# A change to a kernel

A Trainium2 kernel in raw Bass. Each change is traced through the code before it is run; then its result is given, and at the end why.

## The inputs

From the reference program:

~~~python
D_MODEL = 1024
BATCH = 1
SEQ = 1024
DEPTH = 2
N_A = max(1, DEPTH // 2)
N_B = DEPTH - N_A
D_RNN = 1280
RNN_BLOCKS = 10
RNN_BW = D_RNN // RNN_BLOCKS
CONV_WIDTH = 4
LRU_C = 8.0
N_HEADS = 8
QK_NOPE = 128
QK_ROPE = 64
V_DIM = 128
KV_RANK = 256
Q_RANK = 384
ROPE_THETA = 10000.0
Q_BLOCK = 128
ATTN_SCALE = (QK_NOPE + QK_ROPE) ** -0.5
EPS = 1e-6
DA_HEADS = 8
DA_HEAD_DIM = 64
DA_WIDTH = DA_HEADS * 2 * DA_HEAD_DIM
SSD_WIDTH = D_MODEL
SSD_HEAD_DIM = 64
SSD_HEADS = SSD_WIDTH // SSD_HEAD_DIM
SSD_GROUPS = 2
SSD_STATE = 128
SSD_CONV = 4
SSD_CHUNK = 128
SSD_CONV_DIM = SSD_WIDTH + 2 * SSD_GROUPS * SSD_STATE
SW_HEADS = 16
SW_KV_HEADS = 2
SW_GQ = SW_HEADS // SW_KV_HEADS
SW_HEAD_DIM = 64
SW_WIDTH = SW_HEADS * SW_HEAD_DIM
SW_KV_WIDTH = SW_KV_HEADS * SW_HEAD_DIM
WINDOW = 128
EPS_2 = 1e-5
N_EVEN = (DEPTH + 1) // 2
N_ODD = DEPTH // 2
EVEN_IN = 4 * DA_WIDTH + SSD_WIDTH + SSD_CONV_DIM + SSD_HEADS
ODD_IN = 2 * SW_WIDTH + 2 * SW_KV_WIDTH
def setup_inputs(seed=0):
    out = dict(first_inputs(seed))
    for name, value in second_inputs(seed + 1).items():
        if name != "x":
            out[name + "_2"] = value
    return out
def setup_inputs(seed=0):
    import zlib
    import numpy as np
    out = dict(_drawn_inputs(seed))
    spreads = {}
    factors = {'norm_a': 4.263,
     'b_rg': 8.0,
     'b_ig': 8.0,
     'norm_kv': 8.0,
     'kv_norm': 8.0,
     'norm_b': 8.0,
     'q_norm': 8.0,
     'norm_a_2': 2.871,
     'conv_b_a_2': 3.682,
     'ssd_norm_a_2': 4.879,
     'lambda_q1_a_2': 4.699,
     'lambda_k1_a_2': 8.0,
     'subln_a_2': 8.0,
     'norm_c_2': 8.0,
     'b_in_c_2': 5.678,
     'final_norm_2': 22.661,
     'd_skip_a_2': 7.371,
     'sinks_c_2': 36.39}
    for name, (base, spread) in spreads.items():
        noise = np.random.default_rng([zlib.crc32(name.encode()), seed]).standard_normal(out[name].shape)
        drawn = base * np.exp(spread * noise) if base else spread * noise
        out[name] = __import__('jax').numpy.asarray(drawn.astype(out[name].dtype))
    for name, factor in factors.items():
        out[name] = (out[name] * factor).astype(out[name].dtype)
    return out
~~~

## The kernel

This version passes the check below. Parts that the changes do not touch are left out, as marked.

~~~python
from contextlib import ExitStack
import numpy as np
import concourse.bass as bass
from concourse import mybir
from concourse.alu_op_type import AluOpType as ALU
F32 = mybir.dt.float32
F32R = mybir.dt.float32r
ACT = mybir.ActivationFunctionType
AX = mybir.AxisListType
P = 128
S = 1024
HALF = 512
# ... lines 13 to 15 left out
QG = 2 * P
RNN_TILES = 10
MLA_HEADS, Q_KT, KV_KT = 8, 3, 2
# ... lines 19 to 26 left out
BIG = 1e30
# ... lines 28 to 38 left out
VECS = _at
# ... lines 40 to 45 left out
ROWS = _at
class Core:
# ... lines 48 to 51 left out
    def sem(self, name):
        return self.ctx.enter_context(self.nc.semaphore(name))
    def sems(self, prefix, names):
        s = {n: self.nc.alloc_semaphore(name=f"{prefix}_{n}") for n in names.split()}
        self.stage_sems += s.values()
        return s
# ... lines 58 to 108 left out
class Tile:
    def __init__(self, j0, h, per, i):
        self.slot = (j0 + h) % 2
        self.before = (j0 + h) // 2 + (per // 2) * i
        self.first = isinstance(self.before, int) and self.before == 0
# ... lines 114 to 119 left out
def split_hi(act, k, t, width=DT * P):
    act.wait_ge(k.w_loaded[t.slot], t.before * 16 + 16)
    if not t.first:
        act.wait_ge(k.tile_done[t.slot], t.before)
    act.activation(k.w_hi_sb[:, t.slot, 0:width], k.w_raw[:, t.slot, 0:width],
                   ACT.Copy).then_inc(k.w_hi[t.slot], 1)
# ... lines 126 to 129 left out
def three_passes(pe, out, w_hi, w_lo, x_hi, x_lo, first, last):
    pe.matmul(out, w_hi, x_hi, start=first, stop=False)
    pe.matmul(out, w_hi, x_lo, start=False, stop=False)
    return pe.matmul(out, w_lo, x_hi, start=False, stop=last)
def wait_tile(pe, k, t):
    pe.wait_ge(k.w_lo[t.slot], t.before + 1)
    if not t.first:
        pe.wait_ge(k.acc_free[t.slot], t.before)
def multiply_part(pe, k, t, acc, kt, kts, wk0=0, x0=0):
# ... lines 139 to 143 left out
def multiply(pe, k, t, acc, kts, wk0=0, x0=0, operand=None):
# ... lines 145 to 166 left out
def stats_dve(dve, k, s, b, ss, eps):
    v, sd, r, u = (k.stat[:, n, :] for n in range(4))
    dve.wait_ge(s["ss"], b + 1)
    dve.tensor_scalar(v, ss[:, 0:QT], eps, None, ALU.add).then_inc(s["v"], 1)
    link = Link(dve, s["chain"], 5, b)
    dve.wait_ge(s["sd"], b + 1)
    link(dve.reciprocal(r, sd))
    link(dve.tensor_tensor(u, r, r, ALU.mult))
    link(dve.tensor_tensor(u, u, v, ALU.mult))
    link(dve.tensor_scalar(u, u, -0.5, 1.5, ALU.mult, ALU.add))
    link(dve.tensor_tensor(r, r, u, ALU.mult))
# ... lines 178 to 184 stand in the diff
    tiles = Tile(0, 0, 2, 0), Tile(0, 1, 2, 0)
    sq = e.enter_context(nc.sbuf_tensor("begin_sq", [P, 2, S], F32))
    ahead.free = ((s["rb"], 1),)
    ahead.factor_ready = s["spread"]
    block = Stage()
    def gain(d):
        return k.vec[:, VEC["norm_a"] + d:VEC["norm_a"] + d + 1]
    @block.sync
    def _(sp):
        sp.dma_start(k.w_raw[:, 0, :], k.stream[0]).then_inc(k.w_loaded[0], 16)
        sp.dma_start(k.vec[:, :], vec).then_inc(s["vecs"], 16)
        for d in range(DT):
            sp.dma_start(k.resid[:, d, :], x_t[d]).then_inc(s[f"x{d}"], 16)
            if d == 3:
                sp.dma_start(k.w_raw[:, 1, :], k.stream[1]).then_inc(k.w_loaded[1], 16)
        sp.dma_start(k.ident[:, :], const[:, 0:128]).then_inc(s["ident"], 16)
# ... lines 201 to 215 left out
    def _(act):
        act.wait_ge(s["fill"], 1)
        act.activation(k.small[:, 7:8], k.ones[:, 0:1], ACT.Identity)
        split_hi(act, k, tiles[0])
        act.wait_ge(s["vecs"], 16)
        for d in range(DT):
            act.wait_ge(s[f"x{d}"], 16)
            act.activation(k.xh[:, d, :], k.resid[:, d, :], ACT.Identity, scale=gain(d)).then_inc(s["hi"], 1)
        split_hi(act, k, tiles[1])
        for d in range(DT):
            if d >= 3:
# ... lines 227 to 232 stand in the diff
        act.activation(factor[:, :], rb, ACT.Copy).then_inc(s["spread"], 1)
    @block.vector
    def _(dve):
        dve.memset(k.ones[:, :], 1.0).then_inc(s["fill"], 1)
        for n, width in enumerate((1024, 384, 256, 128, 512)):
            dve.memset(k.inv_col[:, n:n + 1], 1.0 / width).then_inc(s["fill"], 1)
        split_lo(dve, k, tiles[0])
        for d in range(DT):
# ... lines 241 to 262 left out
def scale_weights(dve, k, t, gain, done):
    dve.wait_ge(k.w_loaded[t.slot], t.before * 16 + 16)
    w = k.w_raw[:, t.slot, :].rearrange("p (a c) -> p a c", c=P)
    g = k.vec[:, VEC[gain]:VEC[gain] + DT].unsqueeze(2).to_broadcast([P, DT, P])
    dve.tensor_tensor(w, w, g, ALU.mult).then_inc(done, 1)
class Begun:
    def __init__(self, k, prefix, y0, raw, totals):
        self.k, self.y0, self.raw, self.totals = k, y0, raw, totals
        self.j0, self.split = k.tile, 0
        self.s = k.sems(prefix, " ".join(f"in{n}" for n in range(len(raw))) + " hi lo")
# ... lines 273 to 279 left out
    def high(self, act, d, y=None):
# ... lines 281 to 284 left out
        act.activation(k.xh[:, d, half(0)], y, ACT.Copy).then_inc(self.s["hi"], 1)
# ... lines 286 to 303 left out
def project_halves(k, c, prefix, y0, kts, after, out=None, gain=None, begun=None, own=None):
# ... lines 305 to 308 left out
    tiles = 2 * DT
# ... lines 310 to 312 left out
    ahead = 2 if after != "end" else 0
    double = after == "a2"
    eps = EPS1 if after == "latent" else EPS2
    s = k.sems(prefix, "in0 in1 in2 in3 in4 in5 in6 in7 in8 piece0 piece1 piece_hi piece_lo hi lo one one2 sum sum2 ss v sd "
                       "chain diag rb gg scaled nhi nlo ws stored" + (" quarter late" if after == "end" else ""))
    def sb(name, shape, dt=F32):
        return c.enter_context(nc.sbuf_tensor(prefix + "_" + name, shape, dt))
# ... lines 320 to 338 left out
    def load_rest(sp):
        for q in (2, 3):
            t = tile(q)
            sp.wait_ge(k.w_lo[t.slot], t.before)
            sp.dma_start(k.w_raw[:, t.slot, :], k.stream[row(q)]).then_inc(k.w_loaded[t.slot], 16)
# ... lines 344 to 365 left out
    def row(q):
# ... lines 367 to 385 left out
    def load_piece(sp, q):
        if q >= 2:
            sp.wait_ge(s["piece_lo"], q - 1)
        sp.dma_start(w2[:, q % 2, :], k.stream[row(q) + 1][:, 0:extra * P]).then_inc(s[f"piece{q % 2}"], 16)
    def load_weights(sp, q):
        t = tile(q)
        sp.wait_ge(k.w_lo[t.slot], t.before)
        sp.dma_start(k.w_raw[:, t.slot, :], k.stream[row(q)]).then_inc(k.w_loaded[t.slot], 16)
        if extra and q < tiles:
            load_piece(sp, q)
    def piece_high(act, q):
        act.wait_ge(s[f"piece{q % 2}"], 16 * (q // 2) + 16)
        act.activation(w2h[:, q % 2, :], w2[:, q % 2, :], ACT.Copy).then_inc(s["piece_hi"], 1)
# ... lines 399 to 408 left out
    def operand_high(act, q):
# ... lines 410 to 412 left out
        if gain is None:
            act.activation(high[d][:, half(h)], y, ACT.Copy).then_inc(s["hi"], 1)
        else:
            act.activation(high[d][:, half(h)], y, ACT.Identity,
                           scale=k.vec[:, VEC[gain] + d:VEC[gain] + d + 1]).then_inc(s["hi"], 1)
# ... lines 418 to 602 left out
    def _(act):
# ... lines 604 to 613 left out
        def norm(h, d):
            act.wait_ge(s["scaled"], DT * h + d + 1)
            act.activation(k.xh[:, d, half(h)], tmp[:, d % 4, :], ACT.Copy).then_inc(s["nhi"], 1)
        if "first" in own:
            act.wait_ge(*own["first"])
# ... lines 619 to 666 left out
        if double:
            act.wait_ge(s["rb"], 2)
            act.activation(k.kept[:, :], factors(1, 0), ACT.Copy)
# ... lines 670 to 677 left out
    def _(pool):
        for sem, value in own.get("free", ()):
# ... lines 680 to 696 left out
    def _(dve):
# ... lines 698 to 725 left out
        def scaled(h, d):
# ... lines 727 to 734 left out
            if after == "a2":
                g = gg[:, d:d + 1]
            else:
                name = "norm_c2" if after == "c2" else "final2"
                g = k.vec[:, VEC[name] + d:VEC[name] + d + 1]
# ... lines 740 to 754 left out
        def final():
            for d in range(DT):
                x = k.resid[:, d, half(0)]
                dve.scalar_tensor_tensor(out=x, in0=x, scalar=k.vec[:, VEC["final1"] + d:VEC["final1"] + d + 1],
# ... lines 759 to 764 left out
        if double:
            g1, g2 = (k.vec[:, VEC[n]:VEC[n] + DT] for n in ("final1", "norm_a2"))
            dve.tensor_tensor(gg[:, :], g1, g2, ALU.mult).then_inc(s["gg"], 1)
            dve.wait_ge(s["gg"], 1)
        def quarter_scaled(c, d):
            x = quarter(k.resid[:, d, half(1)], c)
            dve.scalar_tensor_tensor(out=x, in0=x, scalar=k.vec[:, VEC["final2"] + d:VEC["final2"] + d + 1],
# ... lines 772 to 848 left out
    link(dve.scalar_tensor_tensor(out=p, in0=p, scalar=1.0, in1=u, op0=ALU.add, op1=ALU.mult))
    link(dve.tensor_scalar(p, p, 2.0, None, ALU.mult))
    link(dve.scalar_tensor_tensor(out=out, in0=x, scalar=0.0, in1=p, op0=ALU.max, op1=ALU.add))
class Ahead:
    count = 6
    def __init__(self, k, c):
        def sb(name, shape, dt=F32):
            return c.enter_context(k.nc.sbuf_tensor("out_a_" + name, shape, dt))
        self.raw = sb("raw", [P, RNN_TILES - 1, HALF])
# ... lines 858 to 874 stand in the diff
    tg = t
    ahead.last = (y, s["y0"], 1)
    r_w = d.enter_context(nc.sbuf_tensor("rnn_r", [P, 2, 2 * P], F32))
    dw = d.enter_context(nc.sbuf_tensor("rnn_decay", [P, 7, RNN_TILES], F32))
    mask, prod = sb("mask", 2 * QG), sb("prod", 64)
    block = Stage()
    last = RNN_TILES - 1
    gates = (k.aux[:, 0, :], k.aux[:, 1, :])
# ... lines 883 to 886 left out
    def col(name, b):
        return k.vec[:, VEC[name] + b:VEC[name] + b + 1]
# ... lines 889 to 891 left out
    def _(sp):
# ... lines 893 to 900 left out
        def load_gates(b):
            if b >= 2:
                sp.wait_ge(s["rg_done"], b - 1)
# ... lines 904 to 907 left out
        sp.dma_start(k.row[:, :], rows.to_broadcast([P, ROWS])).then_inc(s["row"], 16)
        sp.dma_start(mask[:, :], const[:, 128:640]).then_inc(s["mask"], 16)
        sp.dma_start(k.triu[:, :], const[:, 640:768]).then_inc(s["triu"], 16)
# ... lines 911 to 931 left out
        sp.wait_ge(s["triu"], 16)
        sp.wait_ge(s["stored"], 16 * RNN_TILES)
    @block.tensor
    def _(pe):
        for b in range(RNN_TILES):
# ... lines 937 to 941 left out
            pe.wait_ge(s["taps"], 3 * b + 3)
            pe.wait_ge(s["thi"], b)
# ... lines 944 to 947 left out
            mm.then_inc(s["rg_done"], 1)
            if b < last:
                g = g_tile(b + 1)
                wait_tile(pe, k, g)
                for kt in range(DT):
                    mm = multiply_part(pe, k, g, k.acc[:, g.slot, :], kt, DT)
                    if b == last - 1 and kt == 3:
                        mm.then_inc(s["g_front"], 1)
                mm.then_inc(k.tile_done[g.slot], 1)
    @block.scalar
# ... lines 958 to 964 stand in the diff
                           bias=col("conv_b", b)).then_inc(s["conv"], 1)
        def reset_input(b):
            act.wait_ge(s["rg_done"], b + 1)
            act.activation(thr[:, :], gates[0], ACT.Tanh, scale=0.5, bias=col("b_rg", b)).then_inc(s["thr"], 1)
            if b:
                act.wait_ge(s["scan"], b)
            act.activation(thi[:, :], gates[1], ACT.Tanh, scale=0.5, bias=col("b_ig", b)).then_inc(s["thi"], 1)
        front(0)
        act.wait_ge(s["mag"], 1)
        act.activation(dw[:, 3, :], dw[:, 2, :], ACT.Exp, scale=-1.0).then_inc(s["e"], 1)
        for b in range(RNN_TILES):
# ... lines 976 to 985 left out
            act.activation(tg[:, :], sg[:, :], ACT.Tanh, scale=0.5).then_inc(s["tg"], 1)
# ... lines 987 to 1000 left out
            act.wait_ge(s["thr"], b + 1)
            act.activation(a[:, :], thr[:, :], ACT.Exp, scale=k.decay[:, 0, b:b + 1],
                           bias=k.decay[:, 0, b:b + 1]).then_inc(s["a"], 1)
            act.wait_ge(s["sg"], b + 1)
            act.activation(t[:, :], thr[:, :], ACT.Tanh, scale=k.decay[:, 1, b:b + 1],
                           bias=k.decay[:, 1, b:b + 1]).then_inc(s["t"], 1)
            act.wait_ge(s["a"], b + 1)
            act.activation(a2[:, :], a[:, :], ACT.Square).then_inc(s["a2"], 1)
# ... lines 1009 to 1012 left out
            act.activation(a2[:, :], t[:, :], ACT.Sqrt).then_inc(s["root"], 1)
# ... lines 1014 to 1016 left out
    def _(dve):
        def constants():
            link = Link(dve, s["dlink"])
            minus = dw[:, 0, :]
            link(dve.tensor_scalar(minus, k.vec[:, VEC["lam"]:VEC["lam"] + RNN_TILES], -1.0, None, ALU.mult))
            softplus_front(link, dve, minus, dw[:, 1, :], dw[:, 2, :]).then_inc(s["mag"], 1)
            for name, width in (("b_rg", 10), ("b_ig", 10), ("conv_w2", 48), ("conv_b2", 12)):
                at = slice(VEC[name], VEC[name] + width)
                dve.tensor_scalar(k.vec[:, at], k.vec[:, at], 0.5, None, ALU.mult).then_inc(s["half"], 1)
            dve.tensor_copy(k.ident_r[:, :], k.ident[:, :])
            dve.wait_ge(s["mask"], 16)
            dve.tensor_copy(k.mask_r[:, :], mask[:, :])
# ... lines 1029 to 1032 left out
        def lambda_sums():
            link = Link(dve, s["lam_sum"])
            dve.wait_ge(s["row"], 16)
            for n in range(2):
                a_, b_ = ROW["lq1"] + 128 * n, ROW["lk1"] + 128 * n
                link(dve.tensor_tensor(prod[:, :], k.row[:, a_:a_ + 64], k.row[:, b_:b_ + 64], ALU.mult))
                link(dve.tensor_reduce(k.small[:, n:n + 1], prod[:, :], AX.X, ALU.add))
        def lambda_scale():
            link = Link(dve, s["lam_sum"])
            link.n = 4
            dve.wait_ge(s["lam"], 1)
            link(dve.tensor_tensor(k.small[:, 2:3], k.small[:, 3:4], k.small[:, 4:5], ALU.subtract))
# ... lines 1045 to 1053 stand in the diff
                link(dve.scalar_tensor_tensor(out=conv_x(b), in0=u[:, tap:tap + S], scalar=col("conv_w", 10 * tap + b),
# ... lines 1055 to 1063 stand in the diff
            if b:
                dve.wait_ge(s["y"], b)
            if b == last:
                split_lo(dve, k, g_tile(b + 1))
                for q in range(2):
                    ahead.low(dve, q)
            dve.tensor_tensor(sg[:, :], k.acc[:, g.slot, :], factor[:, :], ALU.mult
                              ).then_inc(k.acc_free[g.slot], 1)
            if b == last:
                for q in (2, 3):
                    ahead.low(dve, q)
            dve.wait_ge(s["tg"], b + 1)
            dve.scalar_tensor_tensor(out=sg[:, :], in0=tg[:, :], scalar=1.0, in1=sg[:, :],
                                     op0=ALU.add, op1=ALU.mult).then_inc(s["sg"], 1)
# ... lines 1078 to 1083 left out
            dve.wait_ge(s["thi"], b + 1)
            dve.scalar_tensor_tensor(out=bi[:, :], in0=thi[:, :], scalar=1.0, in1=conv_x(b),
                                     op0=ALU.add, op1=ALU.mult).then_inc(s["bi"], 1)
# ... lines 1087 to 1089 left out
            dve.wait_ge(s["a2"], b + 1)
            dve.wait_ge(s["t"], b + 1)
            dve.scalar_tensor_tensor(out=t[:, :], in0=a2[:, :], scalar=1.0, in1=t[:, :],
# ... lines 1093 to 1098 left out
            dve.wait_ge(s["bi"], b + 1)
            dve.wait_ge(s["root"], b + 1)
            dve.scalar_tensor_tensor(out=bi[:, :], in0=bi[:, :], scalar=0.5, in1=a2[:, :],
                                     op0=ALU.mult, op1=ALU.mult).then_inc(s["bt"], 1)
            dve.wait_ge(s["bt"], b + 1)
            if b:
                dve.wait_ge(s["stored"], 16 * b)
            dve.tensor_tensor_scan(y[:, :], a[:, :], bi[:, :], 0.0, ALU.mult, ALU.add).then_inc(s["scan"], 1)
            dve.wait_ge(s["scan"], b + 1)
            dve.wait_ge(s["sg"], b + 1)
            dve.scalar_tensor_tensor(out=y[:, :], in0=y[:, :], scalar=0.5, in1=sg[:, :],
# ... lines 1110 to 1112 left out
        def scaled_input(h):
            at = half(h)
            dve.scalar_tensor_tensor(out=bi[:, at], in0=bi[:, at], scalar=0.5, in1=a2[:, at], op0=ALU.mult,
                                     op1=ALU.mult).then_inc(s["bt" if h else "bt0"], 1)
        def gated(h):
            at = half(h)
            dve.scalar_tensor_tensor(out=y[:, at], in0=thr[:, at], scalar=0.5, in1=sg[:, at], op0=ALU.mult,
                                     op1=ALU.mult).then_inc(s["y" if h else "y0"], 1)
        ahead.low(dve, 6)
        dve.wait_ge(s["bi"], last + 1)
        dve.wait_ge(s["root"], last + 1)
        scaled_input(0)
        dve.wait_ge(s["bt0"], 1)
        dve.tensor_tensor_scan(thr[:, half(0)], a[:, half(0)], bi[:, half(0)], 0.0, ALU.mult, ALU.add
# ... lines 1127 to 1129 left out
        dve.wait_ge(s["sg"], last + 1)
# ... lines 1131 to 1135 left out
        dve.wait_ge(s["bt"], last + 1)
        dve.tensor_tensor_scan(thr[:, half(1)], a[:, half(1)], bi[:, half(1)], thr[:, HALF - 1:HALF], ALU.mult, ALU.add
# ... lines 1138 to 1149 left out
def latent_attention(k, tables):
    nc = k.nc
    with ExitStack() as outer:
        krope = outer.enter_context(nc.sbuf_tensor("mla_krope", [P, 2, S], F32R))
        rope = outer.enter_context(nc.sbuf_tensor("mla_rope", [P, S], F32))
# ... lines 1155 to 1157 left out
        with ExitStack() as c:
            heads, begun, own = mla_heads(k, c, ka, kb, rope, ready, kept)
            together(k, inputs, heads, project_halves(k, c, "out_b", 0, DT, "a2", begun=begun, own=own))
# ... lines 1161 to 1164 left out
def mla_inputs(k, c, ka, kb, rope, tables):
# ... lines 1166 to 1170 left out
    s = k.sems("mlai", "table ws ra rot kah kac kbl one sum tanh stored0 stored1 normed free hi lo " + STATS)
    shift = k.shift
    def sb(name, shape):
        return c.enter_context(nc.sbuf_tensor("mlai_" + name, shape, F32))
    ckv, cq = sb("ckv", [P, KV_KT, S]), sb("cq", [P, Q_KT, S])
    sq, sum_q = sb("sq", [P, 2, S]), sb("sum_q", [P, S])
    t12 = c.enter_context(nc.sbuf_tensor("mlai_t12", [64, 2, S], F32))
    tg, g = sb("tg", [P, S]), sb("g", [P, 2, S])
# ... lines 1179 to 1201 left out
    def _(pe):
# ... lines 1203 to 1218 left out
        def part(h, n):
# ... lines 1220 to 1225 left out
            if n < len(places) and h == count - 1:
                mm.then_inc(s["free"], 1)
# ... lines 1228 to 1247 left out
    def _(act):
        for h in range(count):
            t = tile(h)
            if h == count - 2:
                act.wait_ge(s["normed"], len(places))
                for n, d in enumerate(places):
                    act.wait_ge(s["free"], n + 1)
                    act.activation(k.xh[:, d, :], latents[n], ACT.Copy).then_inc(s["hi"], 1)
# ... lines 1256 to 1260 left out
            if h < KV_KT:
                act.activation(ckv[:, h, :], acc(h), ACT.Copy).then_inc(k.acc_free[t.slot], 1)
            elif h == KV_KT:
                act.wait_ge(s["rot"], 1)
                act.activation(ka[0:64, :], t12[:, 0, :], ACT.Copy).then_inc(s["kah"], 1)
                act.activation(ka[64:128, :], t12[:, 0, :], ACT.Copy).then_inc(s["kac"], 1)
            elif h < gate0:
                act.activation(cq[:, h - KV_KT - 1, :], acc(h), ACT.Copy).then_inc(k.acc_free[t.slot], 1)
            else:
                prev = tile(h - 1)
                act.wait_ge(k.acc_free[prev.slot], prev.before + 1)
                act.activation(tg[:, :], acc(h), ACT.Tanh, scale=0.5).then_inc(s["tanh"], 1)
# ... lines 1273 to 1338 left out
MLA_ROWS = {"v": 0, "k": 1, "q": 2, "r": 3}
def load_positional(sp, k, t, row):
    sp.wait_ge(k.w_lo[t.slot], t.before)
    for n, done in ((0, k.positional), (1, k.w_loaded[t.slot])):
        sp.dma_start(k.w_raw[:, t.slot, 0:Q_KT * P].rearrange("p (t c) -> p t c", c=P)[:, :, HD * n:HD * n + HD],
                     k.stream[row + 4 * n].rearrange("p (t c) -> p t c", c=P)[:, 0:Q_KT, 0:HD]).then_inc(done, 16)
def mla_heads(k, c, ka, kb, rope, ready, kept):
# ... lines 1346 to 1348 left out
    tiles = [(name, b) for b in range(MLA_HEADS) for name in (MLA_ORDER if b % 2 == 0 else "vqk")]
    k.tile += len(tiles)
    k.shift += 4 * MLA_HEADS - len(tiles)
    s = k.sems("mlah", "ra rb qah qal qh kh vtr vals gate stored s_full top shifted exp rec p pt pth pv y")
    def sb(name, shape, dt=F32):
        return c.enter_context(nc.sbuf_tensor("mlah_" + name, shape, dt))
# ... lines 1355 to 1369 left out
    first = {"v": k.aux[:, 0, :], "r": k.aux[:, 1, :], "q": k.acc[:, 0, :], "k": k.acc[:, 1, :]}
# ... lines 1371 to 1385 left out
    def _(sp):
        def load(n):
# ... lines 1388 to 1391 left out
            row = 4 * tiles[n][1] + MLA_ROWS[tiles[n][0]] if n < len(tiles) else 4 * MLA_HEADS + n - len(tiles)
            sp.wait_ge(k.w_lo[t.slot], t.before)
            sp.dma_start(k.w_raw[:, t.slot, :], k.stream[row0 + row]).then_inc(k.w_loaded[t.slot], 16)
# ... lines 1395 to 1550 left out
    def _(act):
# ... lines 1552 to 1560 left out
        def evacuate(name, b):
            t, par = tile(name, b), b % 2
            act.wait_ge(k.tile_done[t.slot], t.before + 1)
            if name == "v":
                act.activation(vt[:, :], proj("v", b), ACT.Copy).then_inc(k.acc_free[t.slot], 1)
            elif name == "k":
                act.activation(kh[par], proj("k", b), ACT.Copy).then_inc(s["kh"], 1)
            elif name == "r":
                if b:
                    act.wait_ge(s["rb"], b)
                act.activation(t12[:, 1, :], proj("r", b), ACT.Copy).then_inc(k.acc_free[t.slot], 1)
            else:
                act.activation(qh[par], proj("q", b), ACT.Copy).then_inc(s["qh"], 1)
        def rotated(b):
            act.wait_ge(s["rb"], b + 1)
            act.activation(qa[0:64, b % 2, :], t12[head_rows(b), 0, :], ACT.Copy).then_inc(s["qah"], 1)
        def values(b):
            for j in range(2):
                act.wait_ge(s["vtr"], 2 * b + j + 1)
                act.activation(bank(v, j), slots[j], ACT.Copy).then_inc(s["vals"], 1)
# ... lines 1581 to 1594 left out
        for b in range(MLA_HEADS):
            more = b < last
            for t in range(QT):
# ... lines 1598 to 1609 left out
                for n, at, w in pieces(t):
                    act.wait_ge(s["pt"], PIECES * b + n + 1)
                    act.activation(pth[t // 2 % 2][:, at:at + w, (t % 2) * P:(t % 2 + 1) * P],
                                   slots[at // 4][:, 0:w * P].rearrange("p (n q) -> p n q", q=P),
                                   ACT.Copy).then_inc(s["pth"], 1)
# ... lines 1615 to 1761 left out
def differential_attention(k, d, tables):
# ... lines 1763 to 1766 left out
    s = k.sems("da", "tab_k tab_q kbr qbr qbh kac kbl half freed vtr vals tanh y_out stored sq v sd chain scaled turned "
                     "s_full top shifted exp rec p pt pth pv y")
    def sb(name, shape, dt=F32):
        return d.enter_context(nc.sbuf_tensor("da_" + name, shape, dt))
    o = sb("o", [P, 2, S])
    qa, qb, ka, kb = (sb(n, [P, 2, S], F32R) for n in ("qa", "qb", "ka", "kb"))
    vt, v, both, g = (sb(n, [P, S]) for n in ("vt", "v", "both", "g"))
# ... lines 1774 to 1821 left out
                mm.then_inc(s["half"] if n == 0 else k.tile_done[t.slot], 1)
# ... lines 1823 to 1943 left out
    def _(act):
        def value_half(b, n):
# ... lines 1946 to 1950 left out
            act.activation(bank(vt, n), bank(proj, n), ACT.Copy).then_inc(s["freed"] if n == 0 else k.acc_free[t.slot], 1)
        def queries(b, n, src):
# ... lines 1953 to 1957 left out
            for m in range(2):
                q = bank(src[64 * m:64 * m + 64, :], n)
                act.activation(bank(qa[0:64, m, :], n), q, ACT.Copy)
                act.activation(bank(qb[0:64, m, :], n), q, ACT.Copy).then_inc(s["qbh"], 1)
        def keys(b, n):
# ... lines 1963 to 1967 left out
            for m in range(2):
                kk = first_keys[64 * m:64 * m + 64, :] if not b and not n else bank(proj[64 * m:64 * m + 64, :], n)
                act.activation(bank(ka[0:64, m, :], n), kk, ACT.Copy)
                act.activation(bank(ka[64:128, m, :], n), kk, ACT.Copy).then_inc(s["kac"], 1)
        def values(b):
            if b:
                act.wait_ge(s["pv"], 4 * b)
            for j in range(2):
                act.wait_ge(s["vtr"], 2 * b + j + 1)
                act.activation(bank(v, j), slots[j], ACT.Copy).then_inc(s["vals"], 1)
# ... lines 1978 to 1997 left out
        def output(b, g_):
# ... lines 1999 to 2001 left out
            act.activation(o[:, b % 2, g_ * QG:(g_ + 1) * QG], out_v, ACT.Copy).then_inc(s["y"], 1)
# ... lines 2003 to 2009 left out
        def root(b):
# ... lines 2011 to 2013 left out
        act.activation(vt[:, :], proj, ACT.Copy).then_inc(k.acc_free[v_tile(0).slot], 1)
# ... lines 2015 to 2060 left out
    def _(dve):
# ... lines 2062 to 2127 left out
        first = k.vec[64:128, VEC["slope8"]:VEC["slope8"] + 1]
        dve.tensor_scalar(qb[64:128, 0, :], o[64:128, 0, :], first, None, ALU.mult)
        queries(0, 0, k.acc[:, 1, :])
        dve.tensor_scalar(qb[64:128, 1, :], o[64:128, 0, :], first, None, ALU.mult).then_inc(s["qbr"], 1)
# ... lines 2132 to 2170 left out
def heads_and_ssd(k, tables, kept):
    with ExitStack() as c:
# ... lines 2173 to 2176 left out
        conv = conv_tiles(k, m)
# ... lines 2178 to 2184 left out
class Chunks:
    def __init__(self, k, c):
        nc = k.nc
        self.k, self.shift = k, k.shift
        self.s = k.sems("ssd", "in_x0 in_x1 in_z in_c0 in_c1 tx tz tb cb xs btok tanh zs cbm xdt xdd e1 e2 e g hd h yo st yd y1 y2 "
                               "yy dg sq v sd rms yn turned yt stored in_y0 in_y1 in_y2 in_y3 in_y4 in_y5 in_y6 in_y7 "
                               "yhi ylo first added")
        def sb(name, shape):
            return c.enter_context(nc.sbuf_tensor("ssd_" + name, shape, F32))
# ... lines 2194 to 2215 left out
    def operand_high(self, act, d):
        act.wait_ge(self.s[f"in_y{d}"], 16)
        act.activation(self.k.xh[:, d, :], self.raw[d], ACT.Copy).then_inc(self.s["yhi"], 1)
# ... lines 2219 to 2242 left out
    def x_by_token(self, act, b):
        act.wait_ge(self.s["tx"], b + 1)
        act.wait_ge(self.s["xdt"], b) if b else act.wait_ge(self.s["ylo"], 1)
        act.activation(self.work[:, 0:S], self.px, ACT.Copy).then_inc(self.s["xs"], 1)
    def b_by_token(self, act, b):
# ... lines 2248 to 2250 left out
        act.activation(self.btok[:, :], self.pb[:, 0:QG], ACT.Copy).then_inc(self.s["btok"], 1)
    def causal(self, dve, b):
# ... lines 2253 to 2255 left out
        dve.tensor_tensor(self.cbm[:, :, :], self.pb[:, HALF:HALF + QG].rearrange("p (g l) -> p g l", l=P),
                          self.k.triu[:, :].unsqueeze(1).to_broadcast([P, 2, P]), ALU.mult).then_inc(self.s["cbm"], 1)
# ... lines 2258 to 2275 left out
def conv_tiles(k, m):
# ... lines 2277 to 2279 left out
    s = k.sems("conv", "edge taps tanh y stored")
    u = m.work[:, 0:S + 4]
    xc, tg, y = (m.work[:, n * S + 4:(n + 1) * S + 4] for n in (1, 2, 3))
# ... lines 2283 to 2307 left out
    def _(act):
        def tile(i, h):
# ... lines 2310 to 2314 left out
            act.activation(xc[:, :], k.acc[:, t.slot, :], ACT.Identity,
                           scale=k.vec[:, bass.ds(VEC["conv_w2"] + 36 + b, 1)],
                           bias=k.vec[:, bass.ds(VEC["conv_b2"] + b, 1)]).then_inc(k.acc_free[t.slot], 1)
            if not isinstance(i, int) or h:
                split_hi(act, k, Tile(j0, h + 2, 2, i))
            act.wait_ge(s["taps"], 3 * b + 3)
            act.activation(tg[:, :], xc[:, :], ACT.Tanh).then_inc(s["tanh"], 1)
# ... lines 2322 to 2326 left out
    def _(dve):
# ... lines 2328 to 2342 left out
        dve.memset(u[:, 0:3], 0.0).then_inc(s["edge"], 1)
        dve.wait_ge(s["edge"], 1)
        tiles(dve, tile)
    return block
def step_sizes_and_z(k, m):
# ... lines 2348 to 2351 left out
    s = k.sems("dt", "zero turned link mag e ea neg da cs diff exps csc cst stored stored0 stored1 "
# ... lines 2353 to 2425 left out
    def _(act):
        def tile(i, h):
# ... lines 2428 to 2439 left out
            act.activation(z[:, h, :], k.acc[:, t.slot, :], ACT.Copy).then_inc(k.acc_free[t.slot], 1)
# ... lines 2441 to 2447 left out
        act.activation(a, k.row[:, ROW["a_log"]:ROW["a_log"] + SSD_HEADS], ACT.Exp).then_inc(s["ea"], 1)
# ... lines 2449 to 2489 left out
def ssd_chunks(k, m):
# ... lines 2491 to 2541 left out
    def _(pe):
# ... lines 2543 to 2559 left out
        def project(j, n, kts):
# ... lines 2561 to 2574 left out
            if kts[-1] == DT - 1:
                mm.then_inc(k.tile_done[t.slot] if n else s["first"], 1)
# ... lines 2577 to 2633 left out
    def _(act):
# ... lines 2635 to 2637 left out
        def output(b):
# ... lines 2639 to 2642 left out
            act.activation(yt, pz, ACT.Copy).then_inc(s["yt"], 1)
# ... lines 2644 to 2648 left out
        def root(b):
# ... lines 2650 to 2698 left out
    def _(dve):
        def added(j, n):
# ... lines 2701 to 2704 left out
            else:
                dve.wait_ge(s["first"], j + 1)
# ... lines 2707 to 2782 left out
def window_attention(k, c, d, const):
# ... lines 2784 to 2787 left out
    s = k.sems("sw", "table sinks kah kac kal kbc vtr vhi vals qah qal slope graw tanh gate s_full top "
                     "sinkd exp sum rec p pt pth ptl pv y stored")
    def sb(name, shape, dt=F32R):
        return c.enter_context(nc.sbuf_tensor("sw_" + name, shape, dt))
# ... lines 2792 to 2798 left out
    y, tg, vt = k.stat_sq, k.stat_diag, g
# ... lines 2800 to 2802 left out
    acc = k.acc[:, j0 % 2, :]
# ... lines 2804 to 2814 left out
    def rows(e):
# ... lines 2816 to 2820 left out
    def _(sp):
        sp.dma_start(dist[:, 0:QG], const[:, 1024:1280]).then_inc(s["table"], 16)
        sp.dma_start(dist[:, QG:3 * P], const[:, 896:1024]).then_inc(s["table"], 16)
# ... lines 2824 to 2854 left out
    def _(pe):
# ... lines 2856 to 2871 left out
        def pair(i, par, last):
            p = 2 * i + par
            nxt = (q_tile(i, par + 1), g_tile(i, par + 1))
            for n in range(QT):
# ... lines 2876 to 2898 left out
                first = max(n - 1, 0)
# ... lines 2900 to 2919 left out
    def act_queries(act, t, p, par, src):
        act.wait_ge(k.tile_done[t.slot], t.before + 1)
        for e in range(2):
            act.activation(qa[0:64, par, e, :], src[rows(e), :], ACT.Identity,
                           bias=k.vec[rows(e), bass.ds(VEC["b_q"] + p, 1)]).then_inc(s["qah"], 1)
    def act_slopes(act, p, par):
        for e in range(2):
            act.activation(bias[:, par, e, :], dist[:, :], ACT.Copy,
                           scale=k.row[:, bass.ds(ROW["slopes8"] + 2 * p + e, 1)]).then_inc(s["slope"], 1)
    def act_gate(act, t, p):
        act.wait_ge(k.tile_done[t.slot], t.before + 1)
        act.activation(g[:, :], k.acc[:, t.slot, :], ACT.Identity,
                       bias=k.vec[:, bass.ds(VEC["b_g"] + p, 1)]).then_inc(k.acc_free[t.slot], 1)
        act.wait_ge(k.acc_free[t.slot], t.before + 1)
        act.activation(tg[:, :], g[:, :], ACT.Tanh, scale=0.5).then_inc(s["tanh"], 1)
    @block.scalar
    def _(act):
# ... lines 2937 to 2942 left out
        for e in range(2):
            for half, name in ((0, "kah"), (1, "kac")):
                act.activation(ka[rows(half), e, :], k.acc[rows(e), t.slot, :], ACT.Identity,
                               bias=bk[rows(e), :]).then_inc(s[name], 1)
# ... lines 2947 to 2950 left out
        act.activation(v_hi[:, :], k.aux[:, 0, :], ACT.Copy).then_inc(s["vhi"], 1)
# ... lines 2952 to 2954 left out
        def pair(i, par, last):
            p = 2 * i + par
            for n in range(QT):
                N = QT * p + n
                act.wait_ge(s["pt"], N + 1)
                act.activation(pth[:, n % 2, :], turned, ACT.Copy).then_inc(s["pth"], 1)
# ... lines 2961 to 2984 left out
    def dve_queries(dve, t, p, par, e, src):
        dve.wait_ge(s["qah"], 2 * p + e + 1)
        ins = dve.scalar_tensor_tensor(out=qa[64:128, par, e, :], in0=src[rows(e), :],
                                       scalar=k.vec[rows(e), bass.ds(VEC["b_q"] + p, 1)],
                                       in1=as_f32(qa[0:64, par, e, :]), op0=ALU.add, op1=ALU.subtract)
        ins.then_inc(s["qal"] if e == 0 else k.acc_free[t.slot], 1)
    def dve_max(dve, p, n):
# ... lines 2992 to 3005 left out
        dve.tensor_tensor(t[:, 3, :], k.row[:, ROW["sinks"] + 2 * p:ROW["sinks"] + 2 * p + 2], t[:, 2, :], ALU.add
# ... lines 3007 to 3019 left out
    def _(dve):
        bk = k.vec[:, VEC["b_k"]:VEC["b_k"] + 1]
        sinks = slice(ROW["sinks"], ROW["sinks"] + 2 * SW_PAIRS)
        dve.tensor_scalar(less_sink[:, :], k.row[:, sinks], -1.0, None, ALU.mult).then_inc(s["sinks"], 1)
        t = Tile(j0, 0, per, 0)
        for e in range(2):
            for half, name in ((0, "kal"), (1, "kbc")):
                dve.wait_ge(s["kac"], e + 1)
                ins = dve.scalar_tensor_tensor(out=kb[rows(half), e, :], in0=k.acc[rows(e), t.slot, :],
                                               scalar=bk[rows(e), :], in1=as_f32(ka[rows(half), e, :]),
# ... lines 3030 to 3040 left out
        def pair(i, par, last):
            p = 2 * i + par
            for n in range(QT):
# ... lines 3044 to 3058 left out
                if n == 0:
                    dve.wait_ge(s["tanh"], p + 1)
                    dve.scalar_tensor_tensor(out=g[:, :], in0=tg[:, :], scalar=1.0, in1=g[:, :],
# ... lines 3062 to 3075 left out
                for e in range(2):
                    dve.scalar_tensor_tensor(out=y[rows(e), at], in0=out_v[rows(e), e * P:(e + 1) * P], scalar=0.5,
                                             in1=g[rows(e), at], op0=ALU.mult, op1=ALU.mult
# ... lines 3079 to 3081 left out
def build(nc, stream, x_t, const, tables, vec, rows, out, y_dram, g_dram, z_dram, cs_dram, stop=99):
    with ExitStack() as ctx:
        k = Core(nc, ctx)
        k.stream, k.y_dram, k.g_dram, k.z_dram, k.cs_dram = stream, y_dram, g_dram, z_dram, cs_dram
        def sb(name, shape, dt=F32):
            return ctx.enter_context(nc.sbuf_tensor(name, shape, dt))
# ... lines 3088 to 3093 left out
        k.vec = sb("vec", [P, VECS])
        k.row = sb("row", [P, ROWS])
# ... lines 3096 to 3098 left out
        k.triu = sb("triu", [P, P])
# ... lines 3100 to 3109 left out
        k.acc = ctx.enter_context(nc.psum_tensor("acc", [P, 2, S], F32))
        k.aux = ctx.enter_context(nc.psum_tensor("aux", [P, 2, S], F32))
# ... lines 3112 to 3116 left out
            elif name == "w_hi":
                k.w_hi = two
            elif name == "w_lo":
                k.w_lo = two
            elif name == "tile_done":
                k.tile_done = two
            else:
                k.acc_free = two
        with ExitStack() as c:
# ... lines 3126 to 3134 stand in the diff
        k.kept = kept.enter_context(nc.sbuf_tensor("kept_factor", [P, HALF], F32))
        if stop > 1:
            latent_attention(k, tables)
        k.end_layer()
        if stop > 2:
            heads_and_ssd(k, tables, kept)
        k.end_layer()
        if stop > 3:
            with ExitStack() as c:
                with ExitStack() as d:
                    attention, begun, free = window_attention(k, c, d, const)
                own = {"raw": begun.raw, "tmp": None, "free": free}
# ... lines 3147 to 3152 left out
def pack(x, norm_a, w_in_a, conv_w, conv_b, w_rg, b_rg, w_ig, b_ig, lru_lambda, w_out_a, norm_kv,
# ... lines 3154 to 3158 left out
    rows = []
    xb, gate = ft(w_in_a[0][:, :1280]), ft(w_in_a[0][:, 1280:])
    for n in range(RNN_TILES):
        g = np.zeros((1, P, DT * P), np.float32)
        g[0, :, :P], g[0, :, P:2 * P] = w_rg[0, n], w_ig[0, n]
        rows += [xb[n:n + 1], gate[n:n + 1], g]
    one, two = ft(w_out_a[0][:1024]), ft(w_out_a[0][1024:])
    for n in range(DT):
        rows += [one[n:n + 1], two[n:n + 1]]
    swap = np.r_[32:64, 0:32]
    kr = w_dkv[:, 256:]
    rows += [ft(w_dkv[:, :256]), ft(np.concatenate([kr, kr[:, swap]], 1))]
    rows += [ft(w_in_b[0][:, :384]), ft(w_in_b[0][:, 384:])]
    for h in range(MLA_HEADS):
        qr = w_uq[0][:, h, 128:]
        rows += [ft(w_uv[:, h]), ft(w_uk[:, h]), ft(w_uq[0][:, h, :128]),
                 ft(np.concatenate([qr, qr[:, swap]], 1))]
    rows += [ft(w_out_b[0])]
    w = w_in_a_2[0]
    for h in range(DA_HEADS):
        rows += [ft(w[:, 1024 * n + P * h:1024 * n + P * h + P]) for n in (2, 0, 1, 3)]
    dt_w = np.zeros((1024, P), np.float32)
    dt_w[:, :SSD_HEADS] = w[:, 6656:]
    rows += [ft(w[:, 5120:6656]), ft(dt_w), ft(w[:, 4096:5120])]
    rows += [ft(w_out_a_2[0][:1024]), ft(w_out_a_2[0][1024:])]
# ... lines 3184 to 3186 left out
    rows += [ft(w[:, 1024:1152]), ft(w[:, 1152:1280])]
    for p in range(SW_PAIRS):
        rows += [ft(w_q[:, P * p:P * p + P]), ft(w_g[:, P * p:P * p + P])]
    rows += [ft(w_out_c_2[0][order]), np.zeros((2, P, DT * P), np.float32)]
    stream = np.concatenate(rows)
# ... lines 3192 to 3203 left out
    vec = np.zeros((P, VECS), np.float32)
    for name, part in parts.items():
        vec[:, VEC[name]:VEC[name] + part.shape[1]] = part
    vec[:SSD_HEADS, VEC["dt_bias"]] = dt_bias_a_2[0]
    vec[:, VEC["slope8"]:VEC["slope8"] + DA_HEADS] = 8.0 * 2.0 ** -(np.arange(DA_HEADS) + 1.0)
    by_pair = np.arange(16).reshape(2, SW_PAIRS).T.reshape(-1)
    row = np.zeros((1, ROWS), np.float32)
    for name, v in (("a_log", a_log_a_2), ("d_skip", d_skip_a_2), ("sinks", sinks_c_2),
                    ("lq1", lambda_q1_a_2), ("lk1", lambda_k1_a_2), ("lq2", lambda_q2_a_2),
                    ("lk2", lambda_k2_a_2)):
        row[0, ROW[name]:ROW[name] + v.shape[1]] = v[0] if name != "sinks" else v[0][by_pair]
    row[0, ROW["slopes8"]:ROW["slopes8"] + 16] = -8.0 * 2.0 ** (-0.5 * (by_pair + 1.0))
    x_t = np.ascontiguousarray(x[0].T).reshape(DT, P, S)
    return stream, x_t, vec, row
def constants():
    p, j = np.arange(P)[:, None], np.arange(QG)[None]
    ident = np.eye(P)
    mask = np.concatenate([np.where(j > p, -BIG, 0), np.where(j > p + P, -BIG, 0)], 1)
    dist = np.concatenate([np.where((d >= 0) & (d < P), d, BIG) for d in (p - j, P + p - j)], 1)
    const = np.concatenate([ident, mask, np.triu(np.ones((P, P))), dist], 1).astype(np.float32)
# ... lines 3224 to 3231 left out
    return const, np.stack([rope, alibi_q, alibi_k]).astype(np.float32)
def kernel(**inputs):
    import concourse.bacc as bacc
    from concourse.bass_utils import run_bass_kernel_spmd
    stream, x_t, vec, rows = pack(**{n: np.asarray(a) for n, a in inputs.items()})
    const, tables = constants()
    nc = bacc.Bacc("TRN2", target_bir_lowering=False, num_devices=1)
    arrays = {"in_stream": stream, "in_x": x_t, "in_const": const, "in_tables": tables, "in_vec": vec,
              "in_rows": rows}
# ... lines 3241 to 3248 left out
~~~

## The check

Each version is built for the chip and then run in the instruction-level simulator with its race detector on. The run must end, and the outputs must be finite and agree with the reference within bounds. A version can fail by a data race, a semaphore race, a deadlock, NaN or inf, wrong values, a read of memory that it has not written, or a refusal by the build. The simulator fills memory that was never written with NaN and refuses most reads of bytes that still belong to an earlier tile.

## Change 1, to the kernel above

~~~diff
--- before.py
+++ after.py
@@ -178,7 +178,7 @@
     for t in range(QT):
         dve.tensor_scalar(k.stat_diag[:, t * P:(t + 1) * P], k.ident[:, :], r[:, t:t + 1], None,
                           ALU.mult).then_inc(s["diag"], 1)
-def begin(k, e, x_t, const, vec, factor, ahead):
+def begin(k, e, x_t, const, vec, factor, u, ahead):
     nc = k.nc
     s = k.sems("begin", "vecs ident x0 x1 x2 x3 x4 x5 x6 x7 fill sqr sum hi lo spread " + STATS)
     ss, rb = k.aux[:, 1, :], k.aux[:, 0, :]
@@ -227,6 +227,8 @@
                 act.wait_ge(s["sum"], d - 2)
             to = sq[:, d % 2, :] if d else k.stat_sq[:, :]
             act.activation(to, k.resid[:, d, :], ACT.Square).then_inc(s["sqr"], 1)
+        act.wait_ge(k.tile_done[tiles[0].slot], 1)
+        act.activation(u[:, 3:S + 3], k.acc[:, 0, :], ACT.Copy).then_inc(k.acc_free[tiles[0].slot], 1)
         stats_act(act, k, s, 0)
         split_hi(act, k, Tile(0, 0, 2, 1))
         act.wait_ge(s["rb"], 1)
@@ -858,17 +860,16 @@
         self.w2 = [sb(n, [P, 2, 2 * P], dt) for n, dt in (("w2", F32), ("w2h", F32R), ("w2l", F32R))]
     def own(self):
         return {"free": self.free, "raw": [self.raw[:, n, :] for n in range(RNN_TILES - 1)], "w2": self.w2, "ahead": self}
-def rglru(k, d, const, rows, ahead, factor):
+def rglru(k, d, const, rows, ahead, factor, u):
     nc = k.nc
     j0 = k.tile
     k.tile += 2 * RNN_TILES
     k.shift = RNN_TILES
-    s = k.sems("rnn", "row mask triu half r_in0 r_in1 rg_done edge conv taps sg tg thr thi a t a2 v root bi bt "
+    s = k.sems("rnn", "u0 row mask triu half r_in0 r_in1 rg_done edge conv taps sg tg thr thi a t a2 v root bi bt "
                       "scan scan0 y y0 bt0 stored dlink mag e lam_sum lam g_front")
     def sb(name, cols=S, dt=F32):
         return d.enter_context(nc.sbuf_tensor("rnn_" + name, [P, cols], dt))
     sg, a, t = (sb(n) for n in "sg a t".split())
-    u = sb("u", S + 4)
     xc2 = d.enter_context(nc.sbuf_tensor("rnn_xc", [P, 2, S], F32))
     thr, thi, a2, y = (sb(n) for n in "thr thi a2 y".split())
     bi = thi
@@ -958,7 +959,10 @@
     def _(act):
         def front(b):
             x = x_tile(b)
-            act.wait_ge(k.acc_free[x.slot], x.before + 1)
+            if b:
+                act.wait_ge(k.acc_free[x.slot], x.before + 1)
+            else:
+                act.wait_ge(s["u0"], 1)
             if b >= 2:
                 act.wait_ge(s["bi"], b - 1)
             act.activation(conv_x(b), u[:, 3:S + 3], ACT.Identity, scale=col("conv_w", 30 + b),
@@ -1045,9 +1049,13 @@
             link(dve.tensor_scalar(k.neg_lam[:, :], k.small[:, 2:3], LAMBDA_INIT, -1.0, ALU.add, ALU.mult))
         def front(b):
             x = x_tile(b)
-            dve.wait_ge(k.tile_done[x.slot], x.before + 1)
-            dve.tensor_tensor(u[:, 3:S + 3], k.acc[:, x.slot, :], factor[:, :], ALU.mult
-                              ).then_inc(k.acc_free[x.slot], 1)
+            if b:
+                dve.wait_ge(k.tile_done[x.slot], x.before + 1)
+                dve.tensor_tensor(u[:, 3:S + 3], k.acc[:, x.slot, :], factor[:, :], ALU.mult
+                                  ).then_inc(k.acc_free[x.slot], 1)
+            else:
+                dve.wait_ge(k.acc_free[x.slot], x.before + 1)
+                dve.tensor_tensor(u[:, 3:S + 3], k.aux[:, 0, :], u[:, 3:S + 3], ALU.mult).then_inc(s["u0"], 1)
             dve.wait_ge(s["conv"], b + 1)
             link = Link(dve, s["taps"], 3, b)
             for tap in (2, 1, 0):
@@ -1055,9 +1063,10 @@
                                               in1=conv_x(b), op0=ALU.mult, op1=ALU.add))
         dve.memset(u[:, 0:3], 0.0).then_inc(s["edge"], 1)
         dve.wait_ge(s["edge"], 1)
-        dve.wait_ge(ahead.factor_ready, 1)
+        dve.wait_ge(*ahead.free[0])
         front(0)
         constants()
+        dve.wait_ge(ahead.factor_ready, 1)
         for b in range(RNN_TILES):
             g = g_tile(b)
             dve.wait_ge(k.tile_done[g.slot], g.before + 1)
@@ -3126,9 +3135,10 @@
             ahead = Ahead(k, c)
             with ExitStack() as d:
                 factor = d.enter_context(nc.sbuf_tensor("begin_factor", [P, S], F32))
+                u = d.enter_context(nc.sbuf_tensor("rnn_u", [P, S + 4], F32))
                 with ExitStack() as e:
-                    first = begin(k, e, x_t, const, vec, factor, ahead)
-                layer = rglru(k, d, const, rows, ahead, factor)
+                    first = begin(k, e, x_t, const, vec, factor, u, ahead)
+                layer = rglru(k, d, const, rows, ahead, factor, u)
             together(k, first, layer, project_halves(k, c, "out_a", 0, RNN_TILES, "latent", own=ahead.own()))
         k.end_layer()
         kept = ExitStack()
~~~

### Trace

1. Hunks in order.
 - `begin` gains parameter `u`.
 - Its scalar queue gains a wait on `tile_done[0] >= 1` and a Copy of `k.acc[:, 0, :]` (two PSUM banks) into `u[:, 3:S+3]`, raising `acc_free[0]`.
 - `rglru` gains parameter `u` and semaphore `u0`, and loses its own allocation of `u`.
 - Scalar `front(b)` waits on `u0 >= 1` for b = 0 and on `acc_free` otherwise.
 - Vector `front(0)` waits on `acc_free[0] >= 1`, multiplies `k.aux[:, 0, :]` by `u` in place, and raises `u0`.
 - Before `front(0)` the vector queue waits on `ahead.free[0]`, and the `factor_ready` wait moves below `constants()`.
 - `build` allocates `rnn_u` in scope `d`, ahead of `begin`.

2. Can the new wait on `tile_done[0]` hang? The scalar queue has already issued `split_hi` for both tiles, all eight `hi` casts and all eight squares. The old queue also met `tile_done[0] >= 1`, inside `split_hi(act, k, Tile(0, 0, 2, 1))` (before = 1, not first), but after `stats_act`. The tensor queue of `begin` is among lines left out. If tile 0 finished only after work that needs `stats_act`, the early wait would hang. The printed operands of tile 0 need nothing from the statistics, so the printed lines show no cycle.

3. Counts on `acc_free[0]`. `x_tile(0)` is slot 0 with before = 0, and the new Copy raises 0 to 1. Vector `front(0)` waits for 1 and no longer increments. `x_tile(1)` is slot 0 with before = 1: vector `front(1)` raises 1 to 2, and scalar `front(1)` waits for 2. On a middle trip, b = 5, the vector engine raises to 6 and the scalar engine waits for 6; on b = 9 both use 10. The increment by the vector engine in `front(1)` needs `tile_done[0] >= 2`, whose tile needs `acc_free[0] >= 1`, so the two producers are ordered. `acc_free[1]` is untouched. The counts close.

4. Who writes `u` before each read? The scalar Copy fills columns 3 to 1026, and `acc_free[0]` on its completion orders it before the vector multiply. The multiply writes the same columns in place and raises `u0`, which scalar `front(0)` awaits before reading `u`. The memset covers columns 0 to 2, and `edge` is awaited. The taps follow `conv >= 1`, which itself follows `u0`. No unwritten byte and no unordered SBUF access appears here.

5. Does moving `u` put it under live data? Scope `d` now holds `factor` and `u` before `begin_sq` (8192 bytes per partition). When `e` closes, `sg` and `a`, 4096 bytes each, take the place of `begin_sq`, which is what they took before, since `u` used to come after `t`. `begin` grows by 4112 bytes for `u`, while `rglru` keeps the same set of tensors and is by far the larger. Space does not become the limit.

6. Is the new multiply legal? Its inputs are one PSUM tensor and one SBUF tensor, its output is SBUF fp32, and the shapes are [128, 1024]. The PSUM page limits a VectorE instruction to one PSUM tensor input, and this has one. The scalar Copy reads PSUM fp32 and writes SBUF. Both are legal.

7. Is `factor` ready before use? `front(0)` no longer reads it and `constants()` does not. The moved wait precedes the loop, where `sg` at b = 0 is the first reader; `front(1)` comes later. That closes.

8. Which banks does the new Copy touch? `k.acc[:, 0, :]` is 4096 bytes per partition, two banks. Tile 1 is written to `k.acc[:, 1, :]`, other banks. The next tile of slot 0 must pass `acc_free[0] >= 1`, raised by this very Copy. Statistics use `k.aux`. No collision arises from the Copy.

9. Which accesses meet on `k.aux[:, 0, :]`? In `begin`, `rb = k.aux[:, 0, :]`. The scalar queue runs `act.wait_ge(s["rb"], 1)` and then `act.activation(factor[:, :], rb, ACT.Copy).then_inc(s["spread"], 1)`. The vector queue now runs `dve.wait_ge(*ahead.free[0])`, which is `(s["rb"], 1)`, then `dve.wait_ge(k.acc_free[x.slot], x.before + 1)`, then reads `k.aux[:, 0, :]`. `acc_free[0]` was raised before `stats_act`, well before `rb`. So both queues are released by the same increment, and both then stream the same two banks on all four quadrants, for about a thousand cycles each.

10. Does anything order the two? The only semaphore from the factor Copy is `spread`, and the diff moves its wait below `constants()`. In the other direction `u0` is awaited by the scalar queue only in its `front(0)`, after the factor Copy. Neither read is ordered with the other. The old version waited on `factor_ready`, reading only `k.acc`.

11. Is an unordered pair of reads a fault? They change no bytes, but the Trainium skill's PSUM page says two different engines on one bank and quadrant at once raise a collision, ScalarE read with VectorE read included, with wrong data for the readers. The same kernel keeps such pairs apart: in `window_attention` the vector reads of `k.acc[rows(e)]` for `kal` wait on `kac >= e + 1`, the completion of the second scalar read, although their SBUF operand needs only `kah`.

12. Later writers of `aux`: gate matmuls for b = 0 wait for `taps >= 3`, behind the vector multiply and, through `conv`, behind scalar `front(0)`, queued after the factor Copy on a strict FIFO. That is ordered.

13. Weighing: counts, data flow, space and legality hold. The remaining fault is the bank conflict between the scalar factor Copy and the vector multiply, both released by `rb`, with overlap expected on ordinary timing. Some doubt remains over whether the detector counts a read against a read. The forecast is a race report on the banks of `k.aux[:, 0, :]`.

Verdict before the run: it fails with a data race (chance of passing: 27 in 100).

### Result

The version failed with a data race.

~~~text
PsumBankConflict: PSUM bank conflict (core 0): DVE READ(aux) and the earlier Activation READ(aux) both use PSUM bank 4, partitions 0-31, and nothing orders them: the earlier instruction is Activation instruction #23 and engine DVE is only synchronized with Activation instructions through #22.
Prior Instruction I-2077 : ACT Activation wait:S[begin_rb]>=1 out=[dt.float32@begin_factor_set:[[1024, 128], [1, 1024]]] in=[dt.float32@aux_set:[[2048, 128], [1, 1024]], 0, 1, 0] func=ActivationFunctionType.Copy  update:S[begin_spread]++1
Current Instruction I-2607 : DVE TensorTensor wait:S[acc_free0]>=1 out=[dt.float32@rnn_u_set+3:[[1028, 128], [1, 1024]]] in=[dt.float32@aux_set:[[2048, 128], [1, 1024]], dt.float32@rnn_u_set+3:[[1028, 128], [1, 1024]]] op=AluOpType.mult  update:S[rnn_u0]++1
~~~

## Trying a fix

Steps 9 to 11 found it: I-2607, the DVE multiply, and I-2077, the `factor` Copy after `begin_rb`, read bank 4 of `aux` unordered, the DVE being synchronized only through Activation #22, not #23. The multiply must wait for `begin_spread`; the scalar queue needs no change.

~~~diff
--- before.py
+++ after.py
@@ -1065,7 +1065,7 @@
         dve.wait_ge(s["edge"], 1)
         dve.wait_ge(*ahead.free[0])
+        dve.wait_ge(ahead.factor_ready, 1)
         front(0)
         constants()
-        dve.wait_ge(ahead.factor_ready, 1)
         for b in range(RNN_TILES):
             g = g_tile(b)
~~~

`factor_ready` is `spread`, raised when the Copy completes, so the vector read of `aux` follows the scalar read. The Copy waits only on `rb`, not on `u0`, so no cycle forms. The early Copy of `acc` into `u` stays, and no count or allocation changes. The gate matmuls still follow the multiply through `taps`. The remaining risk is a conflict in left-out lines that this first report hid, which looks small. Chance of passing: 90 in 100.

The patched version failed with a data race.

~~~text
RaceCondition: Single-core race (core 0)
WRITE(out_a_hi) without proper synchronization with prior op READ(rnn_t) which is Activation instruction #132, but this WRITE is only synchronized with Activation instructions through #131.
Prior Instruction I-2324 : ACT Activation wait:S[rnn_v]>=10 out=[dt.float32@rnn_a2_set:[[1024, 128], [1, 1024]]] in=[dt.float32@rnn_t_set:[[1024, 128], [1, 1024]], 0, 1, 0] func=ActivationFunctionType.Sqrt  update:S[rnn_root]++1
Current Instruction I-2330 : ACT Activation wait:S[out_a_in8]>=16 out=[dt.float32r@out_a_hi_set:[[2048, 128], [1, 512]]] in=[dt.float32@out_a_raw_set+4096:[[4608, 128], [1, 512]], 0, 1, 0] func=ActivationFunctionType.Copy  update:S[out_a_hi]++1
~~~

### A second try, on top of the first

The bank conflict is gone; a second fault that it hid now shows. ACT I-2330 writes `out_a_hi` over bytes of `rnn_t` that ACT I-2324, the Sqrt at b = 9 (`rnn_v` >= 10), reads, without waiting for Activation #132. Bytes from the start of `factor`: the old order put `t` at 12288 to 16384 and `u` at 16384 to 20496. Allocating `u` ahead of `begin` puts `t` at about 16400 to 20500. `out_a_hi` likely starts at about 16384, laid out for `u`, which is dead by then. A repair must return `u` and `t` to their addresses while `u` exists before `begin`. Allocating `sg`, `a` and `t` before `u` does that for `sg` and `a` too; a single added wait would leave other shifted overlays unproved.

~~~diff
--- before.py
+++ after.py
@@ -861,5 +861,5 @@
     def own(self):
         return {"free": self.free, "raw": [self.raw[:, n, :] for n in range(RNN_TILES - 1)], "w2": self.w2, "ahead": self}
-def rglru(k, d, const, rows, ahead, factor, u):
+def rglru(k, d, const, rows, ahead, factor, u, lead):
     nc = k.nc
     j0 = k.tile
@@ -870,5 +870,5 @@
     def sb(name, cols=S, dt=F32):
         return d.enter_context(nc.sbuf_tensor("rnn_" + name, [P, cols], dt))
-    sg, a, t = (sb(n) for n in "sg a t".split())
+    sg, a, t = lead
     xc2 = d.enter_context(nc.sbuf_tensor("rnn_xc", [P, 2, S], F32))
     thr, thi, a2, y = (sb(n) for n in "thr thi a2 y".split())
@@ -3136,8 +3136,9 @@
             with ExitStack() as d:
                 factor = d.enter_context(nc.sbuf_tensor("begin_factor", [P, S], F32))
+                lead = [d.enter_context(nc.sbuf_tensor("rnn_" + n, [P, S], F32)) for n in ("sg", "a", "t")]
                 u = d.enter_context(nc.sbuf_tensor("rnn_u", [P, S + 4], F32))
                 with ExitStack() as e:
                     first = begin(k, e, x_t, const, vec, factor, u, ahead)
-                layer = rglru(k, d, const, rows, ahead, factor, u)
+                layer = rglru(k, d, const, rows, ahead, factor, u, lead)
             together(k, first, layer, project_halves(k, c, "out_a", 0, RNN_TILES, "latent", own=ahead.own()))
         k.end_layer()
~~~

Every `rnn` tensor regains its passing address, so `out_a_hi` should again lie over `u`. The new risk is `begin_sq`, now at about 20500 to 28700, exactly under `xc2`. The first printed write there is the scalar `front(0)`, after `u0`, hence after `rb` and the statistics that consumed the squares. `begin` needs 12288 bytes more than before, still less than `rglru`. Left-out writers are a small remaining doubt. Chance of passing: 90 in 100.

The patched version passed the check.

The pass, in the simulator and not on a chip, confirms that both faults are gone. The patch cures them and gives up the overlap of the multiply with the `factor` Copy, and the release straight from `rb`; the early Copy into `u` stays. The second try guessed the start of `out_a_hi` from left-out lines, and the pass fits the guess without proving it. Its "must return" is too strict: a wait on the completion of the Sqrt before the write of `out_a_hi` would order the reported pair too, though it would say nothing about other shifted overlays. The wait on `ahead.free[0]` is now redundant, since `spread` follows `rb`.

## Why change 1 failed

The deciding rule is in the first message and in the Trainium skill's PSUM page: two engines on one bank and quadrant need an order, reads against reads included. The first kernel was protected because its vector queue waited on `factor_ready` before `front(0)` and multiplied from `k.acc` and `factor`, never from `aux`.

The second fault has its own rule. Tensors of a closed scope leave their bytes to later ones, so an added or moved allocation can shift tensors allocated after it, and waits laid out for the old overlap may not cover the new one. Those lines were protected by the old order of allocation, with `t` ahead of `u`.

A chip would be harmed if the two reads overlap: that page measures ScalarE-read with VectorE-read as raising `PSUM_COLLISION` with mostly wrong data. The second fault is between a read and a later write on the same scalar queue; the check refuses it, and nothing printed shows what a chip would do with it. No chip run of this kernel is shown.

The trace in hindsight. The forecast of the first failure was right, and steps 9 to 11 decided it. Step 10 has one slip, "reading only `k.acc`": the old multiply also read `factor[:, :]`, which is why it needed `factor_ready`. Step 5 looked only at what lay under `begin_sq` and at total space. It missed that `t` moves about 4100 bytes up, under a tensor of `project_halves`, and so step 13 was wrong to call the bank conflict the remaining fault. `u` is 1028 × 4 = 4112 bytes, and `acc_free[0]` is 1 after the Copy, 6 at b = 5 and 10 at b = 9. The first result settles the doubt in step 13: the detector does report unordered reads by two engines on one PSUM bank and quadrant. Step 2 rested on the left-out tensor queue of `begin`; the patched version keeps its early wait on `tile_done[0]` and ran to the end, so that wait does not hang. Step 3 rested on the left-out `x_tile`.

To carry over. When a change makes one engine read a PSUM bank directly in place of an SBUF copy of it, check that a wait on completion orders that read and the other engine's read of the bank, one way or the other, since a shared start signal orders neither reader. When it also moves an allocation, recompute the address of every tensor after it, and check what later scopes lay over each.
